# A change to a kernel

A Trainium2 kernel in raw Bass for eight cores. Each change is traced through the code before it is run; then its result is given, and at the end why.

## The inputs

From the reference program:

~~~python
D_MODEL = 1024
BATCH = 8
SEQ = 2048
DEPTH = 1
DEC_BATCH = 128
DEC_SEQ = 1
PAST_LEN = 16384
PAGE_SIZE = 128
MIX_WIDTH = D_MODEL
POOL_WINDOWS = (2, 4, 8, 16)
POOL_GROUPS = len(POOL_WINDOWS)
POOL_WIDTH = MIX_WIDTH // 2
POOL_GC = POOL_WIDTH // POOL_GROUPS
POOL_HIST = max(POOL_WINDOWS) - 1
CONV_WIDTH = MIX_WIDTH - POOL_WIDTH
CONV_HEADS = 8
CONV_K = 3
IN_COLS = POOL_WIDTH + 3 * CONV_WIDTH
D_FF = 2816
PLE_DIM = 256
EPS = 1e-6
kernel_name = "hybrid_pool_shortconv_convffn_step"
def setup_inputs(seed: int = 0) -> dict:
    key = jax.random.key(seed)
    ks = iter(jax.random.split(key, 32))
    f32 = jnp.float32
    nrm = lambda shape, s=1.0: (jax.random.normal(next(ks), shape, f32) * s)
    gain = lambda shape: 1.0 + 0.05 * jax.random.normal(next(ks), shape, f32)
    return {
        "x_prompt": nrm((BATCH, SEQ, D_MODEL)),
        "x_sample": nrm((DEC_BATCH, DEC_SEQ, D_MODEL)),
        "state_pool": nrm((DEPTH, DEC_BATCH, POOL_HIST, POOL_WIDTH)),
        "state_conv": nrm((DEPTH, DEC_BATCH, CONV_K - 1, CONV_WIDTH)),
        "state_ffn": nrm((DEPTH, DEC_BATCH, CONV_K - 1, 2 * D_FF)),
        "p_prompt": nrm((DEPTH, BATCH, SEQ, PLE_DIM)),
        "p_sample": nrm((DEPTH, DEC_BATCH, DEC_SEQ, PLE_DIM)),
        "g_mix": gain((DEPTH, D_MODEL)),
        "w_in": nrm((DEPTH, D_MODEL, IN_COLS), D_MODEL ** -0.5),
        "w_pool": nrm((DEPTH, POOL_GROUPS, POOL_GC, POOL_GC), POOL_GC ** -0.5),
        "pool_scale": gain((DEPTH, POOL_WIDTH)),
        "conv_w": nrm((DEPTH, CONV_K, CONV_WIDTH), CONV_K ** -0.5),
        "conv_b": nrm((DEPTH, CONV_WIDTH), 0.02),
        "w_out": nrm((DEPTH, MIX_WIDTH, D_MODEL), MIX_WIDTH ** -0.5),
        "g_ffn": gain((DEPTH, D_MODEL)),
        "w_up": nrm((DEPTH, D_MODEL, 2 * D_FF), D_MODEL ** -0.5),
        "ffn_conv_w": nrm((DEPTH, CONV_K, 2 * D_FF), CONV_K ** -0.5),
        "ffn_conv_b": nrm((DEPTH, 2 * D_FF), 0.02),
        "w_down": nrm((DEPTH, D_FF, D_MODEL), D_FF ** -0.5),
        "g_ple": gain((DEPTH, D_MODEL)),
        "w_ple_gate": nrm((DEPTH, D_MODEL, D_MODEL), D_MODEL ** -0.5),
        "w_ple_proj": nrm((DEPTH, PLE_DIM, D_MODEL), PLE_DIM ** -0.5),
        "g_final": gain((D_MODEL,)),
    }
~~~

## The kernel

This version passes the check below. Parts that the changes do not touch are left out, as marked.

~~~python
import numpy as np
from contextlib import ExitStack
import concourse.bass as bass
import concourse.mybir as mybir
from concourse.bass_utils import run_bass_kernel_spmd
F32 = mybir.dt.float32
F32R = mybir.dt.float32r
AF = mybir.ActivationFunctionType
ALU = mybir.AluOpType
NCORES = 8
NPROMPT = 2048
NS = 16
BW = 416
BN = (416, 416, 416, 408, 408)
# ... lines 15 to 17 left out
NPR_LAST = BN[LASTB] - NS
# ... lines 19 to 28 left out
NW = 10
WCOL = 1024
NUNIT = 102
NRS = 5
EPS = 1e-6
GM, GF, GP, GFIN, PSC, CW, CB, FW, FB, NV = 0, 8, 16, 24, 32, 36, 48, 52, 184, 228
# ... lines 35 to 43 left out
    def tick(self, *name):
        self.n += 1
        assert name not in self.at, name
        self.at[name] = self.n
        return 1
# ... lines 49 to 52 left out
class Lane:
# ... lines 54 to 56 left out
    def wait_ge(self, sem, count):
        if self.seen.get(sem.name, 0) < count:
            self.seen[sem.name] = count
            self.e.wait_ge(sem, count)
# ... lines 61 to 67 left out
    first = [(q, S) for S in up_subs(t, 0, 0) for q in range(3)] if pi == 0 else []
    rest = [(j, S) for j in range(3 if pi == 0 else j0, j1) for S in up_subs(t, pi, j)]
    return first + rest
def conv_subs(t, j):
    return SINGLES[t] if t == 1 and j == 3 else SUBS[t]
def pair_of(subs, b):
# ... lines 74 to 83 stand in the diff
FILL = {0: (1, 0, 2), 1: (2, 0, 5)}
FILL_LAST = (1, 0, 1)
PROJ_ORDER = (0, 1, 2, 4, 5, 6, 3, 7)
X4S = (4, 5, 6, 7)
GSQ = (0, 1, 2, 3, 6, 7, 0, 1)
# ... lines 89 to 100 left out
    return kind in ("ffn", "ple") and b not in (2, LASTB)
# ... lines 102 to 111 left out
class Homes:
    def __init__(self):
        self.bank, self.bank_before = {}, {}
        self.scr, self.scr_before = {}, {}
        self.root, self.root_before = {}, {}
        self.had = {}
        self.next = {"ps": 0, "scr": 0, "rs": 0}
# ... lines 119 to 121 left out
    def take_banks(self, n, *name):
        for i in list(self.cool):
            self.cool[i] -= n
            if self.cool[i] <= 0:
                del self.cool[i]
        p = self.next["ps"]
        for _ in range(16):
            if n == 2 and p % 2:
                p = (p + 1) % 8
            if not any((p + i) in self.held or (p + i) in self.cool for i in range(n)):
                break
            p = (p + 1) % 8
        else:
            raise AssertionError("banks")
        self.next["ps"] = (p + n) % 8
        self.bank[name] = p
        self.bank_before[name] = tuple(self.had.get(("ps", p + i)) for i in range(n))
        for i in range(n):
            self.had["ps", p + i] = name
        return p
    def hold_stat(self, *name):
        for c in (7, 6, 5, 4):
            if c not in self.held:
                self.held.add(c)
                self.bank[("st",) + name] = c
                self.bank_before[("st",) + name] = (self.had.get(("ps", c)),)
# ... lines 148 to 180 left out
    def walk(self):
        self.hold_stat("mix", 0)
        self.rest_stat("mix", 0)
        for t in range(2):
# ... lines 185 to 225 left out
            for bi, b in enumerate(TILES[t]):
# ... lines 227 to 230 left out
    def walk_u_weighed(self):
        for g in range(4):
            self.take_scr("row", (0, 1), g, keep=True)
        for b in TILES[0]:
            if b:
                self.hold_stat("mix", b)
            for g in range(4):
                self.take_banks(1, "u", b, g)
# ... lines 239 to 241 left out
    def walk_u(self, t):
        for bi, b in enumerate(TILES[t]):
            for g in range(4):
                self.take_scr("row", (b,), g, keep=True)
            for g in range(4):
                self.take_banks(1, "u", b, g)
# ... lines 248 to 261 left out
    def walk_conv(self, t):
# ... lines 263 to 279 left out
        for j in range(4):
            for si, S in enumerate(conv_subs(t, j)):
                nf = FILL_LAST if t == 1 and j == 3 else FILL[t]
                self.take_banks(len(S), "cg", j, S)
                self.take_scr("cg", j, S)
                self.take_banks(len(S), "hv", j, S)
# ... lines 286 to 293 stand in the diff
                        self.cool[p + i] = 8
                fill(nf[2])
        for _ in more:
            pass
    def walk_proj(self, t, kind, b):
        blks = TILES[t]
        bi = blks.index(b)
        norm = "ffn" if kind == "po" else "ple"
        if kind == "po" and b == LASTB:
# ... lines 303 to 308 stand in the diff
            if bi and oc == 3:
                self.rest_stat(norm, blks[bi - 1])
# ... lines 311 to 320 stand in the diff
        for oc in range(8):
            self.take_banks(1, "gt", b, oc)
            if bi == 0 and oc == 0 and t == 0:
                self.take_root("mix", 4)
                self.rest_stat("mix", 4)
            self.take_banks(1, "gp", b, oc)
            self.take_scr("gt", b, oc)
# ... lines 328 to 339 left out
def build_pass(found):
    nc = bass.Bass("TRN2", target_bir_lowering=False, dynamic_dma_scratch_size=2048)
    homes = Homes()
    PE, ACT, DVE, POOL = (Tally(found and found[i]) for i in range(4))
    def din(name, shape):
        return nc.dram_tensor(name, shape, F32, kind="ExternalInput").ap()
    def dout(name, shape):
        return nc.dram_tensor(name, shape, F32, kind="ExternalOutput").ap()
    xT = din("xT", [NBLK, 128, 8, BW])
    pT = din("pT", [NBLK, 128, 2, BW]).bitcast(F32R)
    vec_d = din("vec", [128, NV])
    spn_d = din("sp_need", [128, 416])
    sp_d = din("sp_in", [128, 15, 64])
    sc_d = din("sc_in", [128, 2, 64])
# ... lines 354 to 359 stand in the diff
    f_out_d = dout("f_out", [128, 44, 18])
    nps_d = dout("nps", [128, 14, 64])
    ncs_d = dout("ncs", [128, 64])
    nfs_d = dout("nfs", [128, 704])
    unit_cols = [8] * 4 + [8] * 12 + [8] * 8
# ... lines 365 to 367 left out
    assert len(unit_cols) == NUNIT
# ... lines 369 to 375 left out
    with es:
        def sb(name, shape, dt=F32):
            return es.enter_context(nc.sbuf_tensor(name, shape, dt))
# ... lines 379 to 382 left out
        WS = sb("WS", [128, NW, WCOL], F32R)
        RS = sb("RS", [128, NRS, BW])
        WP = sb("WP", [128, 4, 128], F32R)
# ... lines 386 to 394 left out
        INVC = sb("INVC", [128, 4, 16])
        UOUT = sb("UOUT", [128, 4, 31])
        COUT = sb("COUT", [128, 4, 18])
        FOUT = sb("FOUT", [128, 44, 18])
        PS = es.enter_context(nc.psum_tensor("PS", [128, 8, 512], F32))
# ... lines 400 to 407 stand in the diff
        y_out = [sem("y_out%d" % b) for b in range(LASTB)]
        y_last = [sem("y_last%d" % q) for q in range(4)]
        RAW = R[:, RSLOT[3], :, :].rearrange("p k c -> p (k c)")
        U2 = RAW[:, 0:4 * ROWW].rearrange("p (g c) -> p g c", g=4)
        X4 = SCR[:, 4:8, :, :].rearrange("p s b c -> p (s b) c")
        def vcol(c):
            return VEC[:, c:c + 1]
        def r_at(b, k):
            return R[:, RSLOT[b], k, 0:BN[b]]
        def r_wide(S, k):
            return R[:, RSLOT[S[0]]:RSLOT[S[0]] + len(S), k, 0:BN[S[0]]]
        def h_at(b, k, halo=0):
            return H[:, k, HBASE[b] - halo:HBASE[b] + BN[b]]
        def g_at(b, k):
            o = GSLOT[b] * BW
            return GB[:, k, o:o + BN[b]]
        def g_wide(S, k):
            o = GSLOT[S[0]] * BW
            return GB[:, k, o:o + len(S) * BW].rearrange("p (b c) -> p b c", b=len(S))[:, :, 0:BN[S[0]]]
        def scr(i, S, a=0, z=None):
            z = BN[S[0]] if z is None else z
            return SCR[:, i, 0:len(S), 16 + a:16 + z]
        def psv(bank, S, a=0, z=None):
            z = BN[S[0]] if z is None else z
            return PS[:, bank:bank + len(S), a:z]
        def row(S, g, a, z, bi=0, nb=1):
            if S == (2,):
                return U2[:, g:g + 1, 16 + a:16 + z]
            return SCR[:, homes.scr["row", S, g], bi:bi + nb, 16 + a:16 + z]
        def sq_at(kind, b, k):
            if (kind, b) in FOLDED:
                return place_at(kind, b, PLACE[k])
            if kind == "fin":
                o = GSLOT[b] * BW
                return GB[:, GSQ[k], o:o + BN[b]]
            return h_at(b, k)
        def place_at(kind, b, p):
            if (kind, b) == ("mix", 3):
                o = p // 2 * BW
                return GB[:, 6 + p % 2, o:o + BN[b]]
            o = (0 if kind == "mix" else GSLOT[b]) * BW
            return GB[:, GPLACE[p], o:o + BN[b]]
        def norm_in(kind, b, k):
            if (kind, b) == ("mix", 4):
                return X4[:, k, 0:BN[4]]
            return r_at(b, k)
        def root_at(kind, b):
            if (kind, b) in homes.root:
                return RS[:, homes.root[kind, b], 0:BN[b]]
            return PS[:, homes.bank["st", kind, b], 0:BN[b]]
        def stat_at(kind, b):
            return PS[:, homes.bank["st", kind, b], 0:BN[b]]
# ... lines 460 to 469 left out
        def w_at(u, nk):
            return WS[:, u % NW, 0:nk * 128].rearrange("p (k o) -> p k o", k=nk)
        def pe_program(e):
            w = Lane(e)
            ones_taken = {}
            def unit(t, u):
                i = t * NUNIT + u
                w.wait_ge(w_landed[i % NW], 16 * (i // NW + 1))
                return i
            def bank_free(name, i=0):
# ... lines 480 to 486 stand in the diff
                elif old[0] == "st":
                    w.wait_ge(dve_done, DVE("ap", *old[1:], 7))
                else:
                    w.wait_ge(dve_done, DVE(*old))
            def side_by_side(groups, b, nk, rhs, ready, halo=0, order=None, after=None, late=0):
                order = order or tuple(range(nk))
                early, half = groups[:len(groups) - late], nk // 2
                steps = [(i, early) for i in range(half)] + [(i, groups[-late:]) for i in range(half if late else 0)]
                for i, now in steps + [(i, groups) for i in range(half, nk)]:
                    k = order[i]
                    for name, S, u in now:
                        lhs = w_at(u, nk)
                        for bi, c in enumerate(S):
                            if i == 0:
                                bank_free(name, bi)
                            ready(c, k)
                            ins = e.matmul(PS[:, homes.bank[name] + bi, 0:BN[c] + halo], lhs[:, k, :], rhs(c, k),
                                           start=i == 0, stop=i == nk - 1)
                        if i == nk - 1:
                            ins.then_inc(pe_done, PE.tick(*name))
                            PE.also("unit", u)
                    if after and i in after:
                        after[i]()
            def group(name, S, u, nk, rhs, ready, halo=0, mid=None):
                lhs = w_at(u, nk)
                for bi, c in enumerate(S):
                    bank_free(name, bi)
                    for k in range(nk):
                        ready(c, k)
                        ins = e.matmul(PS[:, homes.bank[name] + bi, 0:BN[c] + halo], lhs[:, k, :], rhs(c, k),
                                       start=k == 0, stop=k == nk - 1)
                        if bi == len(S) - 1 and k == nk - 1:
                            ins.then_inc(pe_done, PE.tick(*name))
                            PE.also("unit", u)
                    if bi == 0 and mid:
                        mid()
            def ones(kind, b, n=8):
                todo = terms(kind, b)
                i = ones_taken.get((kind, b), 0)
                for what, m in todo[i:i + n]:
                    if i == 0:
                        bank_free(("st", kind, b))
# ... lines 529 to 542 left out
                    e.matmul(stat_at(kind, b), ONES[:, :], rhs, start=i == 0,
                             stop=i == len(todo) - 1).then_inc(pe_done, PE.tick("one", kind, b, i))
                    i += 1
                    if i == len(todo):
                        PE.also("stat", kind, b)
# ... lines 548 to 550 left out
            def h_ready(kind, halo=None):
                def ready(c, k):
# ... lines 553 to 555 left out
                return ready
# ... lines 557 to 561 left out
            def u_weighed_stage():
                us = [unit(0, 0)]
                for g in range(4):
                    if g:
                        us.append(unit(0, g))
                    group(("u", 0, g), (0,), us[g], 8, g_at, weighed_ready)
                side_by_side([(("u", 1, g), (1,), us[g]) for g in range(4)], 1, 8, g_at, weighed_ready)
                side_by_side([(("u", 2, g), (2,), us[g]) for g in (0, 1)], 2, 8, g_at, weighed_ready,
                             after={3: lambda: ones("mix", 1)})
                side_by_side([(("u", 2, g), (2,), us[g]) for g in (2, 3)], 2, 8, g_at, weighed_ready)
            def u_stage(t):
                ready = h_ready("mix", "hsm")
                for b in TILES[t]:
# ... lines 575 to 588 stand in the diff
                    for si, S in enumerate(conv_subs(t, j)):
                        u = 4 + 3 * j
# ... lines 591 to 598 stand in the diff
                    ones("ffn", b)
                    if t == 1:
                        ones("fin", 2)
                return ready_sums
# ... lines 603 to 622 stand in the diff
                    for q in range(2):
                        u = UP0[pi] + 2 * (j - PARTS[pi][0]) + q
                        first = pi == 0 and n == 0 and q == 0
                        group(("up", q, j, S), S, unit(t, u), 8, h_rhs(2), ready, halo=2,
                              mid=(lambda: ones("ffn", TILES[t][-1])) if first else None)
            def g_ready(t, pi):
                def ready(c, k):
                    j = PARTS[pi][0] + k
                    w.wait_ge(pool_done, POOL("g", j, pair_of(up_subs(t, pi, j), c)))
                return ready
            def down_stage(t, pi):
                ready = g_ready(t, pi)
                nk = PARTS[pi][1] - PARTS[pi][0]
                for gi, ocs in enumerate(down_groups(t)):
                    for S in SUBS[t]:
                        if gi == 0:
                            side_by_side([(("dn", pi, oc, S), S, unit(t, DN0[pi] + oc)) for oc in ocs], S, nk, g_at,
                                         ready, late=(0, 1)[t])
                        else:
                            for oc in ocs:
                                group(("dn", pi, oc, S), S, unit(t, DN0[pi] + oc), nk, g_at, ready)
                    if t == 0 and pi == 1 and gi == 2:
                        ones("mix", 3)
            def last_down_stage(t):
                ready = g_ready(t, 2)
                blks = TILES[t]
                for bi, b in enumerate(blks):
                    side_by_side([(("pd", b, oc), (b,), unit(t, DN0[2] + oc)) for oc in range(4)], b, 8, g_at, ready,
                                 after={3: lambda: ones("ple", blks[bi - 1])} if bi else None)
                    for oc in range(8):
                        if oc >= 4:
                            group(("pd", b, oc), (b,), unit(t, DN0[2] + oc), 8, g_at, ready)
                        if oc > 5 and not chained("ple", b):
                            ones("ple", b, 1)
            def gate_stage(t):
                ready = h_ready("ple")
                blks = TILES[t]
                for bi, b in enumerate(blks):
                    for oc in range(8):
                        u = GT0 + 5 * (oc // 4)
                        group(("gt", b, oc), (b,), unit(t, u + (0, 1, 3, 4)[oc % 4]), 8, h_rhs(0), ready)
# ... lines 664 to 667 left out
                        i = unit(t, u + 2)
                        wp = WS[:, i % NW, 0:1024].rearrange("p (k o) -> p k o", k=2)
                        c0 = (oc % 4) * 128
                        bank_free(("gp", b, oc))
                        w.wait_ge(act_done, ACT("half", b))
                        for k in range(2):
                            ins = e.matmul(PS[:, homes.bank["gp", b, oc], 0:BN[b]], wp[:, k, c0:c0 + 128],
                                           g_at(b, 4 + k), start=k == 0, stop=k == 1)
                        ins.then_inc(pe_done, PE.tick("gp", b, oc))
                        PE.also("unit", i)
# ... lines 678 to 698 left out
        def act_program(e):
            w = Lane(e)
            def scr_free(*name):
# ... lines 702 to 704 left out
                if old[0] in ("row", "sum0", "sum1"):
                    w.wait_ge(dve_done, DVE("sum_end", *old[1:]))
# ... lines 707 to 722 left out
            def square(kind, b, k):
# ... lines 724 to 727 left out
                elif kind == "ffn":
                    w.wait_ge(dve_done, DVE("po", b, k))
# ... lines 730 to 740 left out
                elif k >= 6 and kind == "fin":
                    if b != LASTB and k == 7:
                        w.wait_ge(dve_done, DVE("pair", kind, b, 0))
                    else:
                        w.wait_ge(pe_done, PE("one", kind, b, k - 6))
                e.activation(out=sq_at(kind, b, k), in_=norm_in(kind, b, k),
                             func=AF.Square).then_inc(act_done, ACT.tick("sq", kind, b, k))
            def close(kind, b, func=AF.Ln):
                w.wait_ge(pe_done, PE("stat", kind, b))
                e.activation(out=root_at(kind, b), in_=stat_at(kind, b), func=func, bias=EPSV[:, 0:1],
                             scale=1.0 / 1024.0).then_inc(act_done, ACT.tick("close", kind, b))
# ... lines 752 to 759 left out
            def root(kind, b):
                w.wait_ge(act_done, ACT("close", kind, b))
                e.activation(out=root_at(kind, b), in_=root_at(kind, b), func=AF.Exp,
                             scale=-0.5).then_inc(act_done, ACT.tick("root", kind, b))
# ... lines 764 to 766 left out
            def rows(b, gs):
                S, bi, halo = ((0, 1), b, 0) if b < 2 else ((b,), 0, 0 if b == 2 else 16)
                for g in gs:
                    w.wait_ge(pe_done, PE("u", b, g))
                    if b > 2:
                        scr_free("row", S, g)
                    bk = homes.bank["u", b, g]
                    e.activation(out=row(S, g, -halo, BN[b], bi), in_=PS[:, bk:bk + 1, 0:halo + BN[b]],
                                 func=AF.Copy).then_inc(act_done, ACT.tick("u", b, g))
            def weighed(b, ks):
                w.wait_ge(vec_landed, 16)
                for k in ks:
                    w.wait_ge(x_landed[X_PIECE[b][k]], 16)
                    e.activation(out=g_at(b, k), in_=r_at(b, k), func=AF.Identity,
                                 scale=vcol(GM + k)).then_inc(act_done, ACT.tick("weighed", b, k))
# ... lines 782 to 784 left out
            def close_twice(b):
                w.wait_ge(pe_done, PE("stat", "mix", b))
                e.activation(out=root_at("rows", b), in_=stat_at("mix", b), func=AF.Ln, bias=EPSV[:, 0:1],
                             scale=1.0 / 1024.0).then_inc(act_done, ACT.tick("close", "mix", b))
                w.wait_ge(act_done, ACT("close", "mix", b))
                for name, out in (("mix", stat_at("mix", b)), ("rows", root_at("rows", b))):
                    e.activation(out=out, in_=root_at("rows", b), func=AF.Exp,
                                 scale=-0.5).then_inc(act_done, ACT.tick("root", name, b))
# ... lines 793 to 802 left out
                rows(2, range(4))
                close_twice(2)
            def u_stage(t):
                for b in TILES[t]:
                    rows(b, range(4))
# ... lines 808 to 818 stand in the diff
                        n = BN[S[0]]
                        CG, CV = homes.scr["cg", j, S], homes.scr["cv", j, S]
                        scr_free("cg", j, S)
                        w.wait_ge(pe_done, PE("cg", j, S))
                        e.activation(out=scr(CG, S, -2), in_=psv(homes.bank["cg", j, S], S, 0, n + 2),
                                     func=AF.Copy).then_inc(act_done, ACT.tick("cg", j, S))
                        scr_free("cv", j, S)
                        w.wait_ge(vec_landed, 16)
# ... lines 827 to 834 stand in the diff
                    if bi:
# ... lines 836 to 845 stand in the diff
                for j, S in up_order(t, pi):
                    n = BN[S[0]]
                    for q in range(2):
                        c = j + 22 * q
                        bk, A = homes.bank["up", q, j, S], homes.scr["up", q, j, S]
                        scr_free("up", q, j, S)
                        w.wait_ge(pe_done, PE("up", q, j, S))
                        if LASTB in S:
                            e.activation(out=FOUT[:, c, :], in_=PS[:, bk + S.index(LASTB), NPR_LAST:n + 2],
                                         func=AF.Copy).then_inc(act_done, ACT.tick("fout", c))
                        e.activation(out=scr(A, S), in_=psv(bk, S, 2, n + 2), func=AF.Identity,
                                     scale=vcol(FW + 88 + c),
                                     bias=vcol(FB + c)).then_inc(act_done, ACT.tick("up", q, j, S))
                    A = homes.scr["up", 0, j, S]
                    w.wait_ge(dve_done, DVE("up", 0, j, S))
                    e.activation(out=scr(A, S), in_=scr(A, S), func=AF.Silu).then_inc(act_done, ACT.tick("silu", j, S))
            def half(b):
                v = GB[:, 4:6, GSLOT[b] * BW:GSLOT[b] * BW + BN[b]]
                w.wait_ge(p_landed[b], 16)
                e.activation(out=v, in_=v, func=AF.Copy, scale=0.5).then_inc(act_done, ACT.tick("half", b))
            def last_down_stage(t):
                blks = TILES[t]
                load_ln(0)
                for bi, b in enumerate(blks):
                    if bi:
                        close("ple", blks[bi - 1])
                    for oc in range(8):
# ... lines 873 to 877 left out
                        if bi == len(blks) - 1 and oc == 4:
                            half(blks[0])
            def gate_stage(t):
                blks = TILES[t]
                for bi, b in enumerate(blks):
                    for oc in range(8):
# ... lines 884 to 887 left out
                        scr_free("gt", b, oc)
                        w.wait_ge(pe_done, PE("gt", b, oc))
                        e.activation(out=scr(homes.scr["gt", b, oc], (b,)), in_=psv(homes.bank["gt", b, oc], (b,)),
                                     func=AF.Tanh, scale=0.5).then_inc(act_done, ACT.tick("gt", b, oc))
# ... lines 892 to 895 left out
                        if oc == 6 and b != blks[-1]:
                            half(blks[bi + 1])
                        if bi and oc == 0:
                            square("fin", blks[bi - 1], 7)
                        if bi and t == 0 and oc == 2:
                            close("fin", blks[bi - 1], AF.Identity)
# ... lines 902 to 921 left out
        def dve_program(e):
            w = Lane(e)
            def scr_free(*name):
# ... lines 925 to 927 left out
                if old[0] in ("row", "sum0", "sum1"):
                    w.wait_ge(dve_done, DVE("sum_end", *old[1:]))
# ... lines 930 to 950 left out
            def apply(kind, b, k):
                w.wait_ge(vec_landed, 16)
                w.wait_ge(act_done, ACT("root", kind, b))
                if kind == "mix" and b > 2:
                    w.wait_ge(pe_done, PE("gt", b - 3, 7))
# ... lines 956 to 1009 left out
            def weighed(b, ks):
                w.wait_ge(vec_landed, 16)
# ... lines 1012 to 1045 left out
            def conv_stage(t):
# ... lines 1047 to 1050 left out
                for j in range(4):
                    for S in conv_subs(t, j):
# ... lines 1053 to 1055 left out
                        w.wait_ge(act_done, ACT("cg", j, S))
                        w.wait_ge(pe_done, PE("hv", j, S))
# ... lines 1058 to 1076 left out
                        w.wait_ge(pe_done, PE("bg", j, S))
# ... lines 1078 to 1082 left out
            def add_r(*name):
                kind, b, oc = name
                w.wait_ge(pe_done, PE(*name))
# ... lines 1086 to 1127 left out
            def state_bases():
# ... lines 1129 to 1134 left out
                w.wait_ge(state_landed, 48)
# ... lines 1136 to 1158 left out
            def down_stage(t, pi):
                for gi, ocs in enumerate(down_groups(t)):
                    for S in SUBS[t]:
                        for oc in ocs:
                            w.wait_ge(pe_done, PE("dn", pi, oc, S))
# ... lines 1164 to 1172 left out
            def gate_stage(t):
                blks = TILES[t]
                for bi, b in enumerate(blks):
# ... lines 1176 to 1190 left out
                    for oc in range(8):
                        T = homes.scr["gt", b, oc]
                        w.wait_ge(act_done, ACT("gt", b, oc))
                        w.wait_ge(pe_done, PE("gp", b, oc))
                        e.scalar_tensor_tensor(out=scr(T, (b,)), in0=scr(T, (b,)), scalar=1.0,
                                               in1=psv(homes.bank["gp", b, oc], (b,)), op0=ALU.add,
# ... lines 1197 to 1199 left out
                        if (b, oc) == (LASTB, 7):
                            w.wait_ge(dve_done, DVE("gp", b, oc))
                            e.tensor_tensor(out=r_at(b, oc), in0=SCR[:, T, 0, 16:16 + BN[b]], in1=r_at(b, oc),
# ... lines 1203 to 1214 left out
            for t in range(2):
# ... lines 1216 to 1218 left out
                proj_stage(t, "po", "ffn")
# ... lines 1220 to 1226 left out
        def pool_program(e):
            w = Lane(e)
            sent = [0]
            def weights(n):
                for _ in range(n):
                    i = sent[0]
                    if i == NUNIT * len(TILES):
# ... lines 1234 to 1242 stand in the diff
                    if (p, q) in ADD_SQ:
                        w.wait_ge(act_done, ACT("sq", kind, b, ADD_SQ[p, q]))
                    for before in ADD_AFTER.get((p, q), ()):
                        if kind == "fin" and before in DVE_ADDS:
                            w.wait_ge(dve_done, DVE("pair", kind, b, DVE_ADDS.index(before)))
# ... lines 1248 to 1251 left out
            def conv_stage(t):
# ... lines 1253 to 1255 left out
                def some(n):
                    for _ in range(n):
# ... lines 1258 to 1264 left out
                        if left[g] == 0:
                            S = (LASTB,)
                            w.wait_ge(act_done, ACT("u", LASTB, g))
                            e.tensor_copy(out=UOUT[:, g, :], in_=row(S, g, NPR_LAST - 15, BN[LASTB])[:, 0, :]
                                          ).then_inc(pool_done, POOL.tick("uout", g))
                for j in range(4):
                    for S in conv_subs(t, j):
                        nf = FILL_LAST if t == 1 and j == 3 else FILL[t]
                        some(nf[0])
                        if LASTB in S:
                            o = 16 + NPR_LAST
                            w.wait_ge(dve_done, DVE("hv", j, S))
                            e.tensor_copy(out=COUT[:, j, :],
                                          in_=SCR[:, homes.scr["cg", j, S], S.index(LASTB), o - 2:16 + BN[LASTB]]
# ... lines 1279 to 1281 left out
            def pairs_stage(t, kind):
                blks = TILES[t]
                for bi, b in enumerate(blks):
# ... lines 1285 to 1291 left out
                    for oc in range(8):
# ... lines 1293 to 1303 left out
                        if t == 0 and kind == "ple":
                            fold("mix", 4, *{(1, 5): ((0, 1),),
                                             (2, 3): ((4, 5), (1, 3))}.get((bi, oc), ()))
                        if bi == len(blks) - 1 and oc > 3:
                            weights(1)
                    if kind == "ple":
                        o = GSLOT[b] * BW
                        w.wait_ge(pe_done, PE("pd", b, 7))
                        e.dma_start(out=GB[:, 4:6, o:o + BW], in_=pT[b]).then_inc(p_landed[b], 16)
            def up_stage(t, pi):
                order = up_order(t, pi)
# ... lines 1315 to 1326 left out
            def gate_stage(t):
                blks = TILES[t]
                for bi, b in enumerate(blks):
                    for oc in range(8):
                        if (b, oc) != (LASTB, 7):
                            w.wait_ge(dve_done, DVE("gp", b, oc))
                            e.tensor_tensor(out=r_at(b, oc), in0=SCR[:, homes.scr["gt", b, oc], 0, 16:16 + BN[b]],
                                            in1=r_at(b, oc), op=ALU.add).then_inc(pool_done, POOL.tick("r", b, oc))
                        if t == 0 and bi == 1 and oc == 0:
                            w.wait_ge(pe_done, PE("gt", 0, 7))
# ... lines 1337 to 1358 left out
            e.dma_start(out=VEC[:, :], in_=vec_d).then_inc(vec_landed, 16)
# ... lines 1360 to 1362 left out
            s0 = homes.scr["row", (0, 1), 0]
            assert all(homes.scr["row", (0, 1), g] == s0 + g for g in range(4))
            e.memset(SCR[:, s0:s0 + 4, 0, 0:16], 0.0).then_inc(pool_done, POOL.tick("history", 0))
            for g, wdw in enumerate(POOL_W):
# ... lines 1367 to 1376 left out
            e.dma_start(out=WP[:, :, :], in_=w_pool_d).then_inc(wp_landed, 16)
# ... lines 1378 to 1385 left out
            for t in range(2):
# ... lines 1387 to 1392 left out
                if t == 1:
                    w.wait_ge(pool_done, POOL("hsf_kept"))
                    w.wait_ge(pe_done, PE("bg", 3, (4,)))
# ... lines 1396 to 1398 left out
                for pi in range(3):
                    up_stage(t, pi)
                    if pi < 2:
                        for gi, ocs in enumerate(down_groups(t)):
# ... lines 1403 to 1407 left out
        def sp_program(e):
# ... lines 1409 to 1413 left out
            w.wait_ge(w_landed[0], 16)
# ... lines 1415 to 1419 left out
            for g in range(4):
                w.wait_ge(dve_done, DVE("sum_end", (2,), g))
            e.dma_start(out=RAW[:, 0:416], in_=spn_d).then_inc(state_landed, 16)
            e.dma_start(out=RAW[:, 416:544], in_=sc_d.rearrange("p a b -> p (a b)")).then_inc(state_landed, 16)
            e.dma_start(out=RAW[:, 544:1952], in_=sf_d.rearrange("p a b -> p (a b)")).then_inc(state_landed, 16)
# ... lines 1425 to 1430 stand in the diff
                _, q, j, S = homes.scr_before["x4", s]
                w.wait_ge(pool_done, POOL("g", j, S))
            e.dma_start(out=X4[:, :, 0:BW], in_=xT[4]).then_inc(x_landed[10], 16)
            w.wait_ge(dve_done, DVE("ap", "fin", 0, 7))
            e.dma_start(out=yT[0], in_=R[:, RSLOT[0], :, :]).then_inc(y_out[0], 16)
# ... lines 1436 to 1441 left out
            e.dma_start(out=u_out_d, in_=UOUT[:, :, :]).then_inc(side_out, 16)
            w.wait_ge(pool_done, POOL("cout", 3))
            e.dma_start(out=c_out_d, in_=COUT[:, :, :]).then_inc(side_out, 16)
            w.wait_ge(act_done, ACT("fout", 43))
            e.dma_start(out=f_out_d, in_=FOUT[:, :, :]).then_inc(side_out, 16)
            w.wait_ge(dve_done, DVE("ap", "fin", 3, 7))
            e.dma_start(out=yT[3], in_=R[:, RSLOT[3], :, :]).then_inc(y_out[3], 16)
            for q, (k0, k1) in enumerate(((0, 3), (3, 5), (5, 7), (7, 8))):
# ... lines 1450 to 1452 left out
            w.wait_ge(side_out, 96)
# ... lines 1454 to 1471 left out
    return nc, [c.at for c in (PE, ACT, DVE, POOL)]
def _pack_vec(inp):
    v = np.zeros((128, NV), np.float32)
    v[:, GM:GM + 8] = inp["g_mix"][0].reshape(8, 128).T
    v[:, GF:GF + 8] = inp["g_ffn"][0].reshape(8, 128).T
    v[:, GP:GP + 8] = inp["g_ple"][0].reshape(8, 128).T
    v[:, GFIN:GFIN + 8] = inp["g_final"].reshape(8, 128).T
    v[:, PSC:PSC + 4] = inp["pool_scale"][0].reshape(4, 128).T
    for k in range(3):
        v[:, CW + 4 * k:CW + 4 * k + 4] = inp["conv_w"][0][k].reshape(4, 128).T
        v[:, FW + 44 * k:FW + 44 * k + 44] = inp["ffn_conv_w"][0][k].reshape(44, 128).T
    v[:, CB:CB + 4] = inp["conv_b"][0].reshape(4, 128).T
    v[:, FB:FB + 44] = inp["ffn_conv_b"][0].reshape(44, 128).T
    return v
def _pack_weights(inp):
    out = np.zeros((NUNIT, 128, WCOL), np.float32)
    pos = [0]
    def put(rows, cols):
        nk = rows.shape[0] // 128
        m = rows[:, cols].reshape(nk, 128, -1).transpose(1, 0, 2).reshape(128, -1)
        out[pos[0], :, 0:m.shape[1]] = m
        pos[0] += 1
    def rng(*starts):
        return np.concatenate([np.arange(s, s + 128) for s in starts])
    w_in = inp["w_in"][0]
# ... lines 1497 to 1501 left out
    for oc in range(8):
        put(inp["w_out"][0], rng(128 * oc))
    for (j0, j1) in PARTS:
        for j in range(j0, j1):
            put(inp["w_up"][0], rng(128 * j))
            put(inp["w_up"][0], rng(2816 + 128 * j))
        for oc in range(8):
            put(inp["w_down"][0][128 * j0:128 * j1], rng(128 * oc))
    for q in range(2):
        for oc in (4 * q, 4 * q + 1):
            put(inp["w_ple_gate"][0], rng(128 * oc))
        put(inp["w_ple_proj"][0], np.arange(512 * q, 512 * q + 512))
        for oc in (4 * q + 2, 4 * q + 3):
            put(inp["w_ple_gate"][0], rng(128 * oc))
    assert pos[0] == NUNIT
    return out
def _blocks(a, nk):
    out = np.zeros((NBLK, 128, nk, BW), np.float32)
    for b in range(NBLK):
        out[b, :, :, 0:BN[b]] = a[:, BO[b]:BO[b] + BN[b]].reshape(nk, 128, BN[b]).transpose(1, 0, 2)
    return out
def kernel(**inp):
    inp = {k: np.asarray(v) for k, v in inp.items()}
    f = np.float32
# ... lines 1526 to 1532 stand in the diff
        sl = slice(NS * b, NS * b + NS)
        x = np.concatenate([inp["x_prompt"][b].T, inp["x_sample"][sl, 0].T], axis=1)
        p = np.concatenate([inp["p_prompt"][0, b].T, inp["p_sample"][0, sl, 0].T], axis=1)
        spv = inp["state_pool"][0, sl].reshape(NS, 15, 4, 128).transpose(3, 1, 2, 0)
        scv = inp["state_conv"][0, sl].reshape(NS, 2, 4, 128).transpose(3, 1, 2, 0)
        sfv = inp["state_ffn"][0, sl].reshape(NS, 2, 44, 128).transpose(3, 1, 2, 0)
        need = np.concatenate([spv[:, 15 - POOL_ROWS[g]:15, g, :] for g in range(4)], axis=1)
        m = dict(shared)
        m.update({
            "xT": _blocks(x, 8), "pT": _blocks(p, 2),
            "sp_need": np.ascontiguousarray(need.reshape(128, 416), f),
            "sp_in": np.ascontiguousarray(spv.reshape(128, 15, 64), f),
            "sc_in": np.ascontiguousarray(scv.reshape(128, 2, 64), f),
            "sf_in": np.ascontiguousarray(sfv.reshape(128, 2, 704), f),
# ... lines 1547 to 1551 left out
    y_prompt = np.empty((8, NPROMPT, 1024), f)
    y_sample = np.empty((128, 1, 1024), f)
    npp = np.empty((1, 8, 15, 512), f)
    ncp = np.empty((1, 8, 2, 512), f)
    nfp = np.empty((1, 8, 2, 5632), f)
    nps = np.empty((1, 128, 15, 512), f)
    ncs = np.empty((1, 128, 2, 512), f)
    nfs = np.empty((1, 128, 2, 5632), f)
    for b in range(NCORES):
        o = outs[b]
        sl = slice(NS * b, NS * b + NS)
        y = np.concatenate([o["yT"][q][:, :, 0:BN[q]].transpose(1, 0, 2).reshape(1024, BN[q])
# ... lines 1564 to 1577 left out
~~~

## The check

Each version is built for the chip and then run in the instruction-level simulator with its race detector on. The run must end, and the outputs must be finite and agree with the reference within bounds. A version can fail by a data race, a semaphore race, a deadlock, NaN or inf, wrong values, a read of memory that it has not written, or a refusal by the build. The simulator fills memory that was never written with NaN and refuses most reads of bytes that still belong to an earlier tile. The race detector takes semaphore waits and drains, with what follows from them, as order. Queue order serves between TensorE's matmuls and transposes, except in the row-tile case below; on another engine it does not order a compute instruction's write after an earlier compute instruction's read, whatever the distance. It also counts as data races, when nothing orders them, two engines on one PSUM bank and 32-partition quadrant, reads included; two matmuls from different row tiles of one tiling mode into one bank and quadrant; and two Pool instructions in which different Q7 cores both read or both write the same 16 partitions, the cores being counted from each operand's start partition. A wait on an engine's compute instruction covers its earlier compute instructions. Most reads of SBUF or PSUM bytes last written under another tensor's name are refused, padding included.

## Change 1, to the kernel above

~~~diff
--- before.py
+++ after.py
@@ -74,10 +74,6 @@
     return next(S for S in subs if b in S)
 def down_groups(t):
     return ((0, 1), (2, 3), (4, 5), (6, 7)) if t == 0 else ((0, 1, 2), (3, 4), (5, 6), (7,))
-PROJ_AT = ({(1, 0): (((0, 1), 0),), (1, 1): (((0, 1), 1),), (2, 0): (((2,), 0),), (2, 1): (((2,), 1),),
-            (3, 0): (((0, 1), 2),), (3, 1): (((0, 1), 3),)},
-           {(0, 0): (((3,), 0), ((3,), 1)), (1, 0): (((3,), 2),), (2, 0): (((3,), 3),)})
-PROJ_LEFT = ((((2,), 2), ((2,), 3)), tuple(((4,), g) for g in range(4)))
 SUMS_FIRST = (((0, 1), 0),)
 SUMS = ((((0, 1), 1), ((2,), 0), ((0, 1), 2), ((2,), 1), ((0, 1), 3), ((2,), 2), ((2,), 3)),
         tuple(((4,), g) for g in range(4)))
@@ -286,8 +282,9 @@
                 fill(nf[0])
                 self.take_scr("cv", j, S)
                 fill(nf[1])
-                for S_, g in PROJ_AT[t].get((j, si), ()):
-                    self.take_banks(len(S_), "pm", S_, g)
+                if t == 0 and (j, si) == (3, 0):
+                    for g in range(4):
+                        self.take_banks(1, "wm", 0, g)
                 p = self.take_banks(len(S), "bg", j, S)
                 if j == 3 and S[0] > 2:
                     for i in range(len(S)):
@@ -303,6 +300,12 @@
             self.hold_stat("fin", 2)
         for oc in range(4):
             self.take_banks(1, kind, b, oc)
+        if kind == "po" and b == 0:
+            for g in range(3):
+                self.take_banks(1, "wm", 1, g)
+            again = self.bank["wm", 1, 0]
+            self.bank["wm", 1, 3], self.bank_before["wm", 1, 3] = again, (("wm", 1, 0),)
+            self.had["ps", again] = ("wm", 1, 3)
         for oc in range(8):
             if oc >= 4:
                 self.take_banks(1, kind, b, oc)
@@ -311,10 +314,6 @@
                 if kind == "po" and b == LASTB:
                     self.take_root("fin", 2)
                     self.rest_stat("fin", 2)
-            if not bi and kind == "po":
-                for i, (S, g) in enumerate(PROJ_LEFT[t]):
-                    if 8 - len(PROJ_LEFT[t]) + i - 1 == oc:
-                        self.take_banks(len(S), "pm", S, g)
     def walk_gate(self, t, bi, b):
         if b != 2:
             self.hold_stat("fin", b)
@@ -354,6 +353,7 @@
     sf_d = din("sf_in", [128, 2, 704])
     wst_d = din("wst", [NUNIT, 128, WCOL]).bitcast(F32R)
     w_pool_d = din("w_pool", [128, 4, 128]).bitcast(F32R)
+    wm_d = nc.dram_tensor("wm", [8, 128, WCOL], F32).ap().bitcast(F32R)
     yT = dout("yT", [NBLK, 128, 8, BW])
     u_out_d = dout("u_out", [128, 4, 31])
     c_out_d = dout("c_out", [128, 4, 18])
@@ -400,8 +400,8 @@
         def sem(name):
             return es.enter_context(nc.semaphore(name))
         pe_done, act_done, dve_done, pool_done = (sem(n + "_done") for n in ("pe", "act", "dve", "pool"))
-        vec_landed, wp_landed, state_landed, side_out = (
-            sem(n) for n in ("vec_landed", "wp_landed", "state_landed", "side_out"))
+        vec_landed, wp_landed, state_landed, side_out, wm_stored = (
+            sem(n) for n in ("vec_landed", "wp_landed", "state_landed", "side_out", "wm_stored"))
         x_landed = [sem("x_landed%d" % i) for i in range(12)]
         p_landed = [sem("p_landed%d" % b) for b in range(NBLK)]
         w_landed = [sem("w_landed%d" % i) for i in range(NW)]
@@ -480,7 +480,7 @@
                 old = homes.bank_before[name][i]
                 if old is None:
                     return
-                if old[0] in ("u", "cg", "pm", "gt"):
+                if old[0] in ("u", "cg", "wm", "gt"):
                     w.wait_ge(act_done, ACT(*old))
                 elif old[0] == "st" and old[1:] in homes.root:
                     w.wait_ge(act_done, ACT("close", *old[1:]))
@@ -575,14 +575,13 @@
                     for gs in ((0, 1), (2, 3)):
                         us = [unit(t, g) for g in gs]
                         side_by_side([(("u", b, g), (b,), u) for g, u in zip(gs, us)], b, 8, h_rhs(16), ready, halo=16)
-            def pool_projection(S, g):
-                name = ("pm", S, g)
-                w.wait_ge(wp_landed, 16)
-                for bi, c in enumerate(S):
-                    bank_free(name, bi)
-                    w.wait_ge(dve_done, DVE("sum_end", S, g))
-                    ins = e.matmul(PS[:, homes.bank[name] + bi, 0:BN[c]], WP[:, g, :], g_at(c, g), start=True, stop=True)
-                ins.then_inc(pe_done, PE.tick(*name))
+            def merged(half, gs):
+                slot = [unit(0, 16 + 4 * half + q) for q in range(4)][0] % NW
+                for g in gs:
+                    bank_free(("wm", half, g))
+                    w.wait_ge(act_done, ACT("wp", g))
+                    e.matmul(PS[:, homes.bank["wm", half, g], :], WP[:, g, :], WS[:, slot:slot + 4, g * 128:(g + 1) * 128],
+                             start=True, stop=True).then_inc(pe_done, PE.tick("wm", half, g))
             def conv_stage(t):
                 ready = h_ready("mix", ("halo", None)[t])
                 for j in range(4):
@@ -591,8 +590,8 @@
                         group(("cg", j, S), S, unit(t, u), 8, h_rhs(2), ready, halo=2,
                               mid=(lambda: ones("mix", 2)) if (j, S) == (0, (0, 1)) else None)
                         group(("hv", j, S), S, unit(t, u + 1), 8, h_rhs(2), ready, halo=2)
-                        for S_, g in PROJ_AT[t].get((j, si), ()):
-                            pool_projection(S_, g)
+                        if t == 0 and (j, si) == (3, 0):
+                            merged(0, range(4))
                         group(("bg", j, S), S, unit(t, u + 2), 8, h_rhs(0), ready)
             def closing(t, b):
                 def ready_sums():
@@ -603,20 +602,25 @@
             def out_stage(t):
                 def ready(c, k):
                     if k < 4:
-                        w.wait_ge(act_done, ACT("pm", (0, 1) if c < 2 else (c,), k))
+                        w.wait_ge(dve_done, DVE("sum_end", (0, 1) if c < 2 else (c,), k))
                     else:
                         w.wait_ge(dve_done, DVE("bg", k - 4, pair_of(conv_subs(t, k - 4), c)))
+                def out_unit(oc):
+                    if t == 0:
+                        w.wait_ge(act_done, ACT("wm", oc // 4, 3))
+                    return unit(t, 16 + oc)
                 blks = TILES[t]
                 for bi, b in enumerate(blks):
-                    side_by_side([(("po", b, oc), (b,), unit(t, 16 + oc)) for oc in range(4)], b, 8, g_at, ready,
-                                 order=PROJ_ORDER, after={3: closing(t, blks[bi - 1])} if bi else None)
+                    after = {3: closing(t, blks[bi - 1])} if bi else None
+                    if b == 0:
+                        after = {4: lambda: merged(1, (0, 1, 2)), 6: lambda: merged(1, (3,))}
+                    side_by_side([(("po", b, oc), (b,), out_unit(oc)) for oc in range(4)], b, 8, g_at, ready,
+                                 order=PROJ_ORDER, after=after)
                     for oc in range(8):
                         if oc >= 4:
-                            group(("po", b, oc), (b,), unit(t, 16 + oc), 8, g_at, ready)
+                            group(("po", b, oc), (b,), out_unit(oc), 8, g_at, ready)
                         if oc > 5 and not chained("ffn", b):
                             ones("ffn", b, 1)
-                        if not bi and oc - 7 + len(PROJ_LEFT[t]) in range(len(PROJ_LEFT[t])):
-                            pool_projection(*PROJ_LEFT[t][oc - 7 + len(PROJ_LEFT[t])])
             def up_stage(t, pi):
                 ready = h_ready("ffn", (None, "hsf")[t])
                 for n, (j, S) in enumerate(up_order(t, pi)):
@@ -808,11 +812,19 @@
                     if b == 3:
                         close_copied("fin", 0)
                         close_copied("fin", 1)
-            def pool_projection(S, g):
-                w.wait_ge(pe_done, PE("pm", S, g))
+            def scaled():
+                w.wait_ge(wp_landed, 16)
                 w.wait_ge(vec_landed, 16)
-                e.activation(out=g_wide(S, g), in_=psv(homes.bank["pm", S, g], S), func=AF.Identity,
-                             scale=vcol(PSC + g)).then_inc(act_done, ACT.tick("pm", S, g))
+                for g in range(4):
+                    e.activation(out=WP[:, g, :], in_=WP[:, g, :], func=AF.Identity,
+                                 scale=vcol(PSC + g)).then_inc(act_done, ACT.tick("wp", g))
+            def merged(half):
+                slot = (16 + 4 * half) % NW
+                for g in range(4):
+                    w.wait_ge(pe_done, PE("wm", half, g))
+                    e.activation(out=WS[:, slot:slot + 4, g * 128:(g + 1) * 128],
+                                 in_=PS[:, homes.bank["wm", half, g], :].rearrange("p (q o) -> p q o", q=4),
+                                 func=AF.Copy).then_inc(act_done, ACT.tick("wm", half, g))
             def conv_stage(t):
                 for j in range(4):
                     for si, S in enumerate(conv_subs(t, j)):
@@ -827,8 +839,10 @@
                         w.wait_ge(dve_done, DVE("hv", j, S))
                         e.activation(out=scr(CV, S), in_=scr(CG, S), func=AF.Identity, scale=vcol(CW + 8 + j),
                                      bias=vcol(CB + j)).then_inc(act_done, ACT.tick("cv", j, S))
-                        for S_, g in PROJ_AT[t].get((j, si), ()):
-                            pool_projection(S_, g)
+                        if t == 0 and (j, si) == (0, 0):
+                            scaled()
+                        if t == 0 and (j, si) == (3, 0):
+                            merged(0)
             def out_stage(t):
                 blks = TILES[t]
                 for bi, b in enumerate(blks):
@@ -836,10 +850,10 @@
                         close("ffn", blks[bi - 1])
                     if b == LASTB:
                         close("fin", 2)
+                    if b == 0:
+                        merged(1)
                     for oc in range(8):
                         square("ffn", b, oc)
-                        if not bi and oc - 7 + len(PROJ_LEFT[t]) in range(len(PROJ_LEFT[t])):
-                            pool_projection(*PROJ_LEFT[t][oc - 7 + len(PROJ_LEFT[t])])
             def up_stage(t, pi):
                 if pi == 0:
                     close("ffn", TILES[t][-1])
@@ -1234,9 +1248,15 @@
                         return
                     if i >= NW:
                         w.wait_ge(pe_done, PE("unit", i - NW))
+                    if i - NW in range(16, 24):
+                        w.wait_ge(wm_stored, 128)
                     u, slot = i % NUNIT, i % NW
                     cols = unit_cols[u] * 128
-                    e.dma_start(out=WS[:, slot, 0:cols], in_=wst_d[u, :, 0:cols]).then_inc(w_landed[slot], 16)
+                    src = wst_d[u, :, 0:cols]
+                    if i >= NUNIT and u in range(16, 24):
+                        w.wait_ge(wm_stored, 128)
+                        src = wm_d[u - 16]
+                    e.dma_start(out=WS[:, slot, 0:cols], in_=src).then_inc(w_landed[slot], 16)
                     sent[0] += 1
             def fold(kind, b, *adds):
                 for p, q in adds:
@@ -1425,6 +1445,9 @@
             e.dma_start(out=nfs_d, in_=sf_d[:, 1, :]).then_inc(side_out, 16)
             e.dma_start(out=ncs_d, in_=sc_d[:, 1, :]).then_inc(side_out, 16)
             e.dma_start(out=nps_d, in_=sp_d[:, 1:15, :]).then_inc(side_out, 16)
+            for oc in range(8):
+                w.wait_ge(act_done, ACT("wm", oc // 4, 3))
+                e.dma_start(out=wm_d[oc].bitcast(F32), in_=WS[:, (16 + oc) % NW, :].bitcast(F32)).then_inc(wm_stored, 16)
             w.wait_ge(dve_done, DVE("pools", 3))
             x_in(3, 11)
             for s in X4S:
@@ -1526,7 +1549,7 @@
     shared = {
         "vec": _pack_vec(inp),
         "wst": _pack_weights(inp),
-        "w_pool": np.ascontiguousarray(inp["w_pool"][0].transpose(1, 0, 2), f),
+        "w_pool": np.ascontiguousarray(inp["w_pool"][0].transpose(2, 0, 1), f),
     }
     in_maps = []
     for b in range(NCORES):
~~~

### Trace

1. Hunks in order.
 - `PROJ_AT`, `PROJ_LEFT` go.
 - `walk_conv` takes four banks `("wm", 0, g)` at t=0, (3,0), instead of "pm".
 - `walk_proj` takes three banks for `("wm", 1, 0..2)` after po 0..3 of block 0 and aliases `("wm", 1, 3)` to the first; the "pm" takes go.
 - DRAM tensor `wm` [8,128,1024]; semaphore `wm_stored`.
 - `bank_free`: "pm" becomes "wm".
 - PE: `merged(half, gs)` replaces `pool_projection`; `out_unit` waits at t=0; `ready` uses "sum_end".
 - ACT: `scaled()` rewrites WP; `merged(half)` copies PSUM into WS.
 - Pool: `weights` waits on `wm_stored` and loads units 16 to 23 of tile set 1 from `wm_d`.
 - SP: eight stores of WS to `wm_d`.
 - Host: `w_pool` transposed (2,0,1).

2. Algebra. WP now holds `[o, g, i]`. `scaled` multiplies partition o of group g by `vcol(PSC + g)`, which `_pack_vec` fills with pool_scale[128g+o]. The matmul gives lhsT.T @ rhs = sum over o of w_pool[g,i,o]·scale[o]·w_out[128g+o, col]. `put` lays a unit out as k-major blocks of 128, so columns g*128:(g+1)*128 of a w_out unit are rows 128g on. The old path was projection, scale and w_out with nothing nonlinear between, so multiplying raw sums by the merged block is equal up to rounding. The copy back overwrites exactly block k=g of four units; k=4..7 stay.

3. Slots. PE, half 0: units 16 to 19, slots 6 to 9; half 1: units 20 to 23, slots 0 to 3. ACT: `(16 + 4 * half) % NW` gives 6 and 0. Neither range wraps past 9. The list comprehension calls `unit` for all four before `[0]`, so all four landings are waited for. Output is 4·128 = 512 fp32, one bank exactly, which the Trainium skill gives as the per-matmul limit. Both sides of the ACT copy have shape [128,4,128].

4. WP ordering. The DMA increments `wp_landed`; ACT waits for 16 before its in-place scaling; PE waits `ACT("wp", g)` per group. No printed code reads WP elsewhere. ACT reading and writing F32R in place already occurs in `half(b)`, on GB.

5. Is WS raced between PE and ACT? ACT's copy of group g waits `PE("wm", half, g)`. The next group's matmul may still read, but columns of a different g. PE's first po use calls `out_unit`, which waits `ACT("wm", oc // 4, 3)`; that covers g=0..2. oc 0..3 need half 0, oc 4..7 need half 1. Closed.

6. Can PE hang at `merged(0)`? It stands after hv of (3,(0,1)) and before bg. Units 16 to 19 reuse the slots of units 6 to 9, which belong to conv j=0 and j=1 and are finished. Pool must have issued them without depending on bg of j=3. The conv `weights` calls are left out. A count helps: if the last po block issues units 26 to 29, freed by 16 to 19, units 0 to 25 go earlier. Ten initially, four after u and three per j would put unit 19 at j=1. This fits but is not printed proof. ACT's `merged(0)` follows cv, which needs DVE hv; DVE hv needs cg and hv, both earlier in PE. No printed cycle.

7. Banks at (3,0): cg 2, hv 2, then four single banks, then bg 2. A wm bank that was cg waits ACT cg; one that was hv waits DVE hv; one that was an earlier bg waits DVE bg; all complete without the bg of (3,0). bg on a wm bank waits `ACT("wm", 0, g)`, which needs only wm matmuls already issued. Closed.

8. Banks at po block 0. Four po groups are open through i=7 while `merged(1, (0, 1, 2))` runs after i=4. With one stat bank held, seven circulate: 4 + 3. The three wm banks then miss the po banks. With two held, wm(1,2) would fall on po 0's bank and wait `DVE("po", 0, 0)`, which cannot come before i=7: a deadlock. Is only one held? Fin 2 is held only for LASTB, and mix 0 is rested at the start; the rests of mix 1 and 2 and the hold of ffn 0 lie in omitted lines. The mix roots in PSUM are needed only until h is applied, and h is read throughout conv. Nothing printed shows a second hold.

9. `wm(1,3)` after i=6 reuses wm(1,0)'s bank; `bank_before` is `(("wm", 1, 0),)`, so `bank_free` waits `ACT("wm", 1, 0)`. ACT calls `merged(1)` at block 0 before any square, so that copy does not wait on po. The next taker of the bank sees `had` = wm(1,3). PSUM reader and writer are thus ordered by bank, as the skill's collision rule demands. `after` fires once per i because `late` is 0.

10. oc 4 of block 0 waits `ACT("wm", 1, 3)`, which needs i=6: in `ready` sum_end 3 and bg 2 at most, and in `bank_free` the banks' previous owners, up to bg 3. None of these needs ACT work behind `merged(1)`. Closed.

11. Removed waits. PE formerly waited on ACT "pm" before reading `g_at(c, k)`, k<4. `pool_projection` itself read the same bytes after `DVE("sum_end", S, g)`, so the sum is their last writer; `ready` now waits on that directly with S = (0,1), (2,), (3,) or (4,). The sums still left by then are drained by `for _ in more` in the walk.

12. Stores. SP waits `ACT("wm", oc // 4, 3)`, then reads slots 6..9 and 0..3. Landing is ordered through PE and ACT. Slot reuse is by units 26 to 33; `i - NW in range(16, 24)` selects exactly these and waits `wm_stored` 128 = 8·16. Only the full total is awaited, so the skill's warning about DMAs sharing a semaphore does not bite. Both sides are bitcast to F32, so no cast on SP's HWDGE queue.

13. Can Pool's wait at unit 26 hang? It comes after `PE("unit", 16)`, hence after both merges. SP's earlier printed waits are sum_end (2,) and load work, all from conv or before. The x load for block 3 moves behind these stores, but is first used later. No cycle.

14. Second trip: i=118..125 have u 16..23, `i >= NUNIT`, source `wm_d[0..7]`, each [128,1024], 8·128 columns. Written in full before the 128. Units 24 and 25 of trip 0 take neither branch.

15. t=1 banks: removing "pm" leaves the two bg banks cooling. After (3,) cools at 8, three single takes leave 5; plus the (4,) bank and one stat, five banks remain for four po groups. By LASTB the cooling has expired. No assertion.

16. Weighing: no printed fault. The riskiest new access is wm half 1 among open po groups, closed by the 4+3 banks and the `ACT("wm", 1, 0)` wait, given one held stat. Residual doubts are that hidden hold count, Pool's hidden issue points, and the builder's view of a three-dimensional moving operand. The forecast is a pass.

Verdict before the run: it passes the check (chance of passing: 77 in 100).

### Result

The version passed the check. It also gave the right result on a Trainium2 chip.

## Why change 1 passed

A near version deadlocked:

~~~text
DeadlockException: Deadlock detected!
simulate(): machine quiescent with 5 timeline(s) still parked — deadlock:
  Core 0: PE waits for DVE, DVE waits for PE.
  Core 0: PE is stuck at I-591 (EventSemaphore, just before kernel.py:580): dve_done (Sem102) is 120 and must be >= 121. DVE I-6260 (TensorTensor, kernel.py:1099) would add 1, but comes 1 instruction after I-6259, where DVE is stuck; 720 more instructions would add to it.
  Core 0: DVE is stuck at I-6259 (EventSemaphore, just before kernel.py:1099): pe_done (Sem100) is 65 and must be >= 67. PE I-592 (Matmult, kernel.py:580) would add 1, but comes 1 instruction after I-591, where PE is stuck; 443 more instructions would add to it.
[cut]
~~~

From that version to this one:

~~~diff
--- before.py
+++ after.py
@@ -302,6 +302,9 @@
             self.take_banks(1, kind, b, oc)
         if kind == "po" and b == 0:
-            for g in range(4):
+            for g in range(3):
                 self.take_banks(1, "wm", 1, g)
+            again = self.bank["wm", 1, 0]
+            self.bank["wm", 1, 3], self.bank_before["wm", 1, 3] = again, (("wm", 1, 0),)
+            self.had["ps", again] = ("wm", 1, 3)
         for oc in range(8):
             if oc >= 4:
@@ -573,7 +576,7 @@
                         us = [unit(t, g) for g in gs]
                         side_by_side([(("u", b, g), (b,), u) for g, u in zip(gs, us)], b, 8, h_rhs(16), ready, halo=16)
-            def merged(half):
+            def merged(half, gs):
                 slot = [unit(0, 16 + 4 * half + q) for q in range(4)][0] % NW
-                for g in range(4):
+                for g in gs:
                     bank_free(("wm", half, g))
                     w.wait_ge(act_done, ACT("wp", g))
@@ -589,5 +592,5 @@
                         group(("hv", j, S), S, unit(t, u + 1), 8, h_rhs(2), ready, halo=2)
                         if t == 0 and (j, si) == (3, 0):
-                            merged(0)
+                            merged(0, range(4))
                         group(("bg", j, S), S, unit(t, u + 2), 8, h_rhs(0), ready)
             def closing(t, b):
@@ -609,5 +612,7 @@
                 blks = TILES[t]
                 for bi, b in enumerate(blks):
-                    after = {3: closing(t, blks[bi - 1])} if bi else {4: lambda: merged(1)} if t == 0 else None
+                    after = {3: closing(t, blks[bi - 1])} if bi else None
+                    if b == 0:
+                        after = {4: lambda: merged(1, (0, 1, 2)), 6: lambda: merged(1, (3,))}
                     side_by_side([(("po", b, oc), (b,), out_unit(oc)) for oc in range(4)], b, 8, g_at, ready,
                                  order=PROJ_ORDER, after=after)
~~~

The likeliest break was a slot cycle over PSUM banks in the first po block, where four po groups stay open while `merged(1, ...)` needs banks. With a stat bank held, seven circulate, so 4 po banks leave 3. The walk therefore takes `for g in range(3)` and aliases `("wm", 1, 3)` to the bank of `("wm", 1, 0)`, with `(("wm", 1, 0),)` as its predecessor. `bank_free` then waits only for `ACT("wm", 1, 0)`, a copy that precedes the squares of block 0 and needs no po result.

The near version took four banks, `for g in range(4)`. Its message shows PE at I-591 wanting `dve_done` 121 while at 120; the DVE instruction that would add it waits for `pe_done` 67 while at 65, and PE's I-592, just behind the stuck wait, would add one. Counted from the hunk header at 573, line 580 of the near version is the `e.matmul` of `merged`, where only `bank_free` can wait on `dve_done`. That matmul would be count 66, and DVE needs 67, the very next PE tick. No printed DVE wait names a "wm" tick, and after the fourth matmul of `merged(1)` the next tick is po 0, so the fourth matmul waits for `DVE("po", 0, 0)` while po 0 cannot finish before its eighth k step. The message names no buffers; the pairing follows from these lines and counts.

The deciding rule is from the code: `bank_free` waits for the bank's previous owner, and an open po group stops only at `i == nk - 1`. The version also gave the right result on a chip.

The trace in hindsight. Step 8 decided it: 4 + 3 banks, and the deadlock a taken po bank would bring; step 9 closed the alias. Step 15 agrees with the printed lines: the bank of (3,) cools at 8, and the three single takes, cg, hv and bg of (4,), bring it to 5 before po. It assumes that `fill(nf[2])`, whose takes are left out, takes no bank. Steps 6, 8 and 13 rested partly on left-out lines: Pool issue points, the stat hold count and earlier SP waits. The pass settles for the simulator that these hold and that the builder accepts the moving operand; the chip run gave the right result too.

To carry over. When matmuls with their own PSUM banks are inserted among accumulation groups still open, count circulating banks and check that each inserted group's previous bank owner can finish without the open groups.
